# Prompt attention pipeline of phase 1: on-chip buffer tags and the interleaving of prompt pairs, input sums and projection products

A Trainium2 kernel in Tile, reviewed for correctness before it was run.

## The reference

~~~python
import jax, jax.numpy as jnp
from jax import lax
import numpy as np
D_MODEL = 1024
BATCH = 1
SEQ = 256
DEPTH = 2
DEC_BATCH = 1
DEC_SEQ = 2048
PAST_LEN = 512
GRID_W = 64
N_MIXERS = 2
N_CONV_LAYERS = (DEPTH + 1) // 2
N_NA_LAYERS = DEPTH // 2
CONV_WIDTH = D_MODEL
CONV_K = 31
N_HEADS = 16
HEAD_DIM = D_MODEL // N_HEADS
NA_WIDTH = N_HEADS * HEAD_DIM
NA_ROW_WIN = 8
NA_COL_WIN = 16
Q_BLOCK = 128
EPS = 1e-6
NEG_INF = -1e30
kernel_name = 'hybrid_conv_natten_prefix_dit_step'
def rms_norm(x, g):
    x32 = x.astype(jnp.float32)
    y = x32 * lax.rsqrt(jnp.mean(x32 * x32, axis=-1, keepdims=True) + EPS)
    return y.astype(x.dtype) * g
def layer_norm(x, g, b):
    x32 = x.astype(jnp.float32)
    mu = jnp.mean(x32, axis=-1, keepdims=True)
    var = jnp.mean(jnp.square(x32 - mu), axis=-1, keepdims=True)
    return ((x32 - mu) * lax.rsqrt(var + EPS)).astype(x.dtype) * g + b
def ada_params(cvec, w, b):
    m = jax.nn.silu(cvec) @ w + b
    return jnp.split(m, 3, axis=-1)
def modulate(x, g, shift, scale):
    return rms_norm(x, g) * (1 + scale[:, None]) + shift[:, None]
def conv_branch(h, w_in, dw_w, dw_b, ln_g, ln_b, w_out):
    a, b, z = jnp.split(h @ w_in, 3, axis=-1)
    u = a * jax.nn.sigmoid(b)
    u = lax.conv_general_dilated(
        u, dw_w[:, None, :], window_strides=(1,),
        padding=[(CONV_K // 2, CONV_K // 2)],
        dimension_numbers=('NWC', 'WIO', 'NWC'),
        feature_group_count=CONV_WIDTH) + dw_b
    u = layer_norm(u, ln_g, ln_b)
    u = jax.nn.silu(u) * jax.nn.silu(z)
    return u @ w_out
def na_project(h, w_in):
    B, L, _ = h.shape
    q, k, v, z = jnp.split(h @ w_in, 4, axis=-1)
    heads = lambda t: t.reshape(B, L, N_HEADS, HEAD_DIM)
    return heads(q), heads(k), heads(v), z
def context_attention(q, k, v):
    B, L, H, Dh = q.shape
    nb = L // Q_BLOCK
    q = q * (HEAD_DIM ** -0.5)
    qb = q.reshape(B, nb, Q_BLOCK, H, Dh).swapaxes(0, 1)
    def attend(qi):
        s = jnp.einsum('bqhd,bkhd->bhqk', qi, k).astype(jnp.float32)
        p = jax.nn.softmax(s, axis=-1).astype(v.dtype)
        return jnp.einsum('bhqk,bkhd->bqhd', p, v)
    o = lax.map(attend, qb)
    return o.swapaxes(0, 1).reshape(B, L, H * Dh)
def neighbourhood_attention(q, k, v, k_ctx, v_ctx, rpb):
    B, N, H, Dh = q.shape
    rows = N // GRID_W
    kr = min(NA_ROW_WIN, rows)
    kc = NA_COL_WIN
    ncb = GRID_W // kc
    kc2 = 2 * kc
    blk_start = np.clip(np.arange(ncb) * kc - kc // 2, 0, GRID_W - kc2)
    key_col = blk_start[:, None] + np.arange(kc2)[None, :]
    q_col = np.arange(GRID_W).reshape(ncb, kc)
    q_start = np.clip(q_col - kc // 2, 0, GRID_W - kc)
    in_win = (key_col[:, None, :] >= q_start[..., None]) & (key_col[:, None, :] < q_start[..., None] + kc)
    dc_idx = np.clip(key_col[:, None, :] - q_col[..., None] + kc - 1, 0, 2 * kc - 2)
    mask = jnp.asarray(in_win)[:, :, None, :]
    q = q * (HEAD_DIM ** -0.5)
    k_grid = k.reshape(B, rows, GRID_W, H, Dh)
    v_grid = v.reshape(B, rows, GRID_W, H, Dh)
    q_rows = q.reshape(B, rows, ncb, kc, H, Dh).swapaxes(0, 1)
    n_loc = kr * kc2
    def row_block(args):
        r, qb = args
        rs = jnp.clip(r - kr // 2, 0, rows - kr)
        k_rows = lax.dynamic_slice_in_dim(k_grid, rs, kr, axis=1)
        v_rows = lax.dynamic_slice_in_dim(v_grid, rs, kr, axis=1)
        k_blk = k_rows[:, :, key_col]
        v_blk = v_rows[:, :, key_col]
        s_loc = jnp.einsum('bjqhd,brjkhd->bhjqrk', qb, k_blk).astype(jnp.float32)
        dr_idx = rs + jnp.arange(kr) - r + NA_ROW_WIN - 1
        bias = rpb[:, dr_idx][:, :, dc_idx]
        bias = bias.transpose(0, 2, 3, 1, 4).astype(jnp.float32)
        s_loc = jnp.where(mask, s_loc + bias, NEG_INF).reshape(B, H, ncb, kc, n_loc)
        s_ctx = jnp.einsum('bjqhd,blhd->bhjql', qb, k_ctx).astype(jnp.float32)
        p = jax.nn.softmax(jnp.concatenate([s_loc, s_ctx], axis=-1), axis=-1).astype(v.dtype)
        p_loc = p[..., :n_loc].reshape(B, H, ncb, kc, kr, kc2)
        p_ctx = p[..., n_loc:]
        o = (jnp.einsum('bhjqrk,brjkhd->bjqhd', p_loc, v_blk)
             + jnp.einsum('bhjql,blhd->bjqhd', p_ctx, v_ctx))
        return o.reshape(B, GRID_W, H * Dh)
    out = lax.map(row_block, (jnp.arange(rows), q_rows))
    return out.swapaxes(0, 1).reshape(B, N, H * Dh)
def setup_inputs(seed: int = 0) -> dict:
    key = jax.random.key(seed)
    ks = jax.random.split(key, 20)
    f32 = jnp.float32
    nrm = lambda k, shape, s: jax.random.normal(k, shape, f32) * s
    return {
        'x_prompt': nrm(ks[0], (BATCH, SEQ, D_MODEL), 1.0),
        'x_sample': nrm(ks[1], (DEC_BATCH, DEC_SEQ, D_MODEL), 1.0),
        'c': nrm(ks[2], (DEC_BATCH, D_MODEL), 1.0),
        'cache_k': nrm(ks[3], (DEC_BATCH, N_NA_LAYERS, PAST_LEN, N_HEADS, HEAD_DIM), 1.0),
        'cache_v': nrm(ks[4], (DEC_BATCH, N_NA_LAYERS, PAST_LEN, N_HEADS, HEAD_DIM), 1.0),
        'c_ctx': nrm(ks[5], (D_MODEL,), 1.0),
        'norm_g': 1.0 + nrm(ks[6], (DEPTH, D_MODEL), 0.02),
        'ada_w': nrm(ks[7], (DEPTH, D_MODEL, 3 * D_MODEL), 0.5 * D_MODEL ** -0.5),
        'ada_b': nrm(ks[8], (DEPTH, 3 * D_MODEL), 0.02),
        'conv_w_in': nrm(ks[9], (N_CONV_LAYERS, D_MODEL, 3 * CONV_WIDTH), D_MODEL ** -0.5),
        'conv_dw_w': nrm(ks[10], (N_CONV_LAYERS, CONV_K, CONV_WIDTH), CONV_K ** -0.5),
        'conv_dw_b': nrm(ks[11], (N_CONV_LAYERS, CONV_WIDTH), 0.02),
        'conv_ln_g': 1.0 + nrm(ks[12], (N_CONV_LAYERS, CONV_WIDTH), 0.02),
        'conv_ln_b': nrm(ks[13], (N_CONV_LAYERS, CONV_WIDTH), 0.02),
        'conv_w_out': nrm(ks[14], (N_CONV_LAYERS, CONV_WIDTH, D_MODEL), CONV_WIDTH ** -0.5),
        'na_w_in': nrm(ks[15], (N_NA_LAYERS, D_MODEL, 4 * NA_WIDTH), D_MODEL ** -0.5),
        'na_rpb': nrm(ks[16], (N_NA_LAYERS, N_HEADS, 2 * NA_ROW_WIN - 1, 2 * NA_COL_WIN - 1), 0.1),
        'na_w_out': nrm(ks[17], (N_NA_LAYERS, NA_WIDTH, D_MODEL), NA_WIDTH ** -0.5),
        'final_g': 1.0 + nrm(ks[18], (D_MODEL,), 0.02),
    }
def reference(x_prompt, x_sample, c, cache_k, cache_v, c_ctx, norm_g, ada_w, ada_b,
              conv_w_in, conv_dw_w, conv_dw_b, conv_ln_g, conv_ln_b, conv_w_out,
              na_w_in, na_rpb, na_w_out, final_g):
    x = x_prompt
    new_k, new_v = [], []
    for i in range(DEPTH):
        shift, scale, gate = ada_params(c_ctx[None], ada_w[i], ada_b[i])
        h = modulate(x, norm_g[i], shift, scale)
        j = i // N_MIXERS
        if i % N_MIXERS == 0:
            out = conv_branch(h, conv_w_in[j], conv_dw_w[j], conv_dw_b[j],
                              conv_ln_g[j], conv_ln_b[j], conv_w_out[j])
        else:
            q, k, v, z = na_project(h, na_w_in[j])
            new_k.append(k)
            new_v.append(v)
            out = (context_attention(q, k, v) * jax.nn.silu(z)) @ na_w_out[j]
        x = x + gate[:, None] * out
    y_prompt = rms_norm(x, final_g)
    new_cache_k = jnp.stack(new_k, axis=1)
    new_cache_v = jnp.stack(new_v, axis=1)
    x = x_sample
    for i in range(DEPTH):
        shift, scale, gate = ada_params(c, ada_w[i], ada_b[i])
        h = modulate(x, norm_g[i], shift, scale)
        j = i // N_MIXERS
        if i % N_MIXERS == 0:
            out = conv_branch(h, conv_w_in[j], conv_dw_w[j], conv_dw_b[j],
                              conv_ln_g[j], conv_ln_b[j], conv_w_out[j])
        else:
            q, k, v, z = na_project(h, na_w_in[j])
            att = neighbourhood_attention(q, k, v, cache_k[:, j], cache_v[:, j], na_rpb[j])
            out = (att * jax.nn.silu(z)) @ na_w_out[j]
        x = x + gate[:, None] * out
    y_sample = rms_norm(x, final_g)
    return (y_prompt, y_sample, new_cache_k, new_cache_v)
_drawn_inputs = setup_inputs
def setup_inputs(seed=0):
    import zlib
    import numpy as np
    out = dict(_drawn_inputs(seed))
    spreads = {}
    factors = {'cache_k': 5.229,
     'cache_v': 4.376,
     'norm_g': 2.965,
     'conv_dw_b': 8.0,
     'conv_ln_g': 8.0,
     'conv_ln_b': 8.0,
     'na_rpb': 64.0,
     'final_g': 8.202}
    for name, (base, spread) in spreads.items():
        noise = np.random.default_rng([zlib.crc32(name.encode()), seed]).standard_normal(out[name].shape)
        drawn = base * np.exp(spread * noise) if base else spread * noise
        out[name] = __import__('jax').numpy.asarray(drawn.astype(out[name].dtype))
    for name, factor in factors.items():
        out[name] = (out[name] * factor).astype(out[name].dtype)
    return out
~~~

## The kernel before

This version deadlocked:

~~~text
DeadlockException: Deadlock detected!
Tile pa1_v_14603 (needed by I-14604, InstDMACopy from kernel.py::1322) is waiting for a slot of tag 'v' of pool 'pq' (bufs=1); all of that tag's slots are held by pa0_v_14559.
Tile pa2_z_14661 (needed by I-14662, InstDMACopy from kernel.py::1324) is waiting for a slot of tag 'z' of pool 'pq' (bufs=2); all of that tag's slots are held by pa0_z_14561, pa1_z_14605.
Tile pa1_T0_14899 (needed by I-14901, InstMatmult from kernel.py::1347) is waiting for a slot of tag 'tr' of pool 'ps2' (bufs=2); all of that tag's slots are held by pa0_T0_14777, pa0_T1_14778.
Tile pa0_pt0_14787 (needed by I-14788, InstTensorCopy from kernel.py::1353) is waiting for a slot of tag 'pp' of pool 'pq' (bufs=2); all of that tag's slots are held by pa1_p_14642, pa2_p_14731.
Tile pa4_k_14856 (needed by I-14857, InstDMACopy from kernel.py::1315) is waiting for a slot of tag 'k' of pool 'pq' (bufs=1); all of that tag's slots are held by pa3_k_14740.
Tile pa4_qh_14858 (needed by I-14860, InstDMACopy from kernel.py::1320) is waiting for a slot of tag 'qh' of pool 'pq' (bufs=1); all of that tag's slots are held by pa3_qh_14742.
Tile pa4_ql_14859 (needed by I-14862, InstDMACopy from kernel.py::1320) is waiting for a slot of tag 'ql' of pool 'pq' (bufs=1); all of that tag's slots are held by pa3_ql_14743.
Tile pa3_S1_14944 (needed by I-14945, InstMatmult from kernel.py::1636) is waiting for a slot of tag 'S' of pool 'pqs' (bufs=1); all of that tag's slots are held by pa3_S0_14830.
[cut]
~~~

Parts that the change does not touch are left out, as marked.

~~~python
import itertools
from contextlib import ExitStack
import numpy as np
import concourse.bass as bass
import concourse.tile as tile
from concourse import mybir
from concourse._compat import with_exitstack
from concourse.masks import make_identity
F32 = mybir.dt.float32
F32R = mybir.dt.float32r
BF16 = mybir.dt.bfloat16
AF = mybir.ActivationFunctionType
ALU = mybir.AluOpType
AX = mybir.AxisListType
P = 128
D = 1024
NK = D // P
NPR = 256
NSA = 2048
NTOK = NPR + NSA
TAPS = 31
HALF = TAPS // 2
GAP = NPR + HALF + 1
VCOLS = GAP + NSA
EPS = 1e-6
NH = 16
DH = 64
GW = 64
KR = 8
KC = 16
NCTX = 512
LO_AHEAD = 13
POOL_PACE = 1.18
DVE_PACE = 1.1
ADA_TIME = 3.1
ACT_FIRST = 0.5
LN_FIRST = 2
LN_GAP = 66.0
LN_TIMES = (0, 6, 14, 18, 21, 25, 33, 37, 47, 49, 52, 54, 54.1, 60, 62)
ADA_AHEAD = 4.0
ADA_LAG = 3.5
LEAD = 1.9
TMP = 3
WAIT = 3
NEAR = 3
W2_STEPS = 14, 22
START = 45.0
W_START = {1: (0.55, 25.8, 26.6), 0: (26.0, 38.6, 39.5), 2: (36.0, 52.0, 52.6)}
FIRST = {(1, 0): [(32.5, range(4)), (43.4, range(4, 8))], (0, 0): [(44.8, range(4)), (45.5, range(4, 8))]}
ADA_START = {2: (15.2, 18.1, 20.0, 20.6, 22.5), 0: (21.2, 23.9, 25.7, 26.3, 28.0), 3: (26.9, 31.7, 31.8, 33.6, 33.9), 1: (21.0, 34.0, 38.2, 39.0, 39.8, 40.6)}
PREP = [(0, 0, 5.2, 1.4, [(28.0, 4), (41.0, 5)], "ACT", "DVE"), (1, 0, 8.0, 1.4, [(30.0, 4), (42.9, 2), (43.8, 3)], "ACT", "DVE"),
        (1, 2, 11.0, 1.4, [(31.8, 2), (32.7, 2), (45.0, 2), (45.9, 3)], "ACT", "DVE"), (2, 0, 49.0, 1.6, [(54.0, 9)], "DVE", "DVE"), (2, 2, 54.5, 1.6, [(60.0, 9)], "DVE", "DVE")]
FAR = 2.0 ** 99
HALF_SET = 384
FACTORS = "11", "T1", "T2", "22", "T3", "21", "T4"
SUMS_OF_INPUTS = ("11", "21", "22", "T1", "T2", "T3", "T4")
WEIGHTS_AHEAD = {"rest": 6, "values": 2}
BIAS_ROWS = 2 * KR - 1
BIAS_COLS = 2 * KC - 1
BIAS_LEN = (BIAS_ROWS - 1) * BIAS_COLS + 48
RPB_PAD = 256
RPB_PITCH = NH * BIAS_ROWS * BIAS_COLS + 2 * RPB_PAD
KEY_ROWS = [(0, 11), (4, 15), (12, 15), (20, 12)]
CW = 8
JFIRST = [0, 1, 3, 4]
JKIND = [0, 1, 1, 2]
JBIAS = [16, 8, 8, 0]
GKIND = [0, 1, 1, 2]
class Kern:
    def __init__(self, ctx, tc, io):
# ... lines 71 to 74 left out
        self.cp = ctx.enter_context(tc.tile_pool(name="consts", bufs=1))
        self.dr = ctx.enter_context(tc.tile_pool(name="scratch", bufs=1, space=bass.MemoryType.DRAM))
        d = lambda name, shape: self.dr.tile(shape, F32, name=name, tag=name)
# ... lines 78 to 101 left out
    def t4(self, dt, name, shape=None):
        return self.sp.tile(shape or [P, NK, P], dt, tag="t4", name=name)
    def st(self, dt, name, shape):
        return self.sp.tile(shape, dt, tag="st", name=name)
    def slot(self, dt, name, shape, late=True):
        return (self.lp if late else self.rp).tile(shape, dt, tag="slot", name=name, bufs=4 if late else 3)
    def mm_bank(self, name, tag="mm"):
        return self.ps.tile([P, 512], F32, tag=tag, name=name, bufs=2)
# ... lines 110 to 113 left out
    def constants(self):
        nc, cp, io = self.nc, self.cp, self.io
        self.ident = cp.tile([P, P], F32, tag="ident", name="ident")
        make_identity(nc, self.ident)
        self.ones = cp.tile([P, P], F32, tag="ones", name="ones")
        nc.vector.memset(self.ones, 1.0 / D)
        self.mhalf = cp.tile([P, 1], F32, tag="mhalf", name="mhalf")
        nc.vector.memset(self.mhalf, -0.5)
        c = self.vectors("cond", [io["c_ctx"], io["c"][0]], lambda rows: nc.scalar.activation(rows, rows, AF.Silu))()
        self.cs = cp.tile([P, NK, 32], F32, tag="cs", name="cs")
        nc.vector.memset(self.cs, 0.0)
        nc.vector.tensor_copy(self.cs[:, :, 0:2], c.rearrange("p g k -> p k g"))
        self.sel = cp.tile([P, 2], F32, tag="sel", name="sel")
        nc.vector.tensor_reduce(out=self.sel, in_=self.ident.rearrange("p (j x) -> p x j", x=32)[:, 0:2], axis=AX.X, op=ALU.add)
    def vectors(self, name, srcs, change=None):
# ... lines 129 to 139 left out
        def columns():
# ... lines 141 to 144 left out
            vecs = self.cp.tile([P, nr // NK, NK], F32, tag=name, name=name)
# ... lines 146 to 148 left out
    def more_constants(self):
# ... lines 150 to 155 left out
        self.shift = [cp.tile([P, 2, NK], F32, tag=f"shift{i}", name=f"shift{i}") for i in range(2)]
        self.gs = [cp.tile([P, 2, NK], F32, tag=f"gs{i}", name=f"gs{i}") for i in range(2)]
        yield
    def conv_constants(self):
# ... lines 160 to 162 left out
        self.carry = self.up.tile([P, NK, 2, HALF + 1], F32, tag="carry", name="carry", bufs=1)
# ... lines 164 to 168 left out
        self.dw = self.up.tile([P, NK, TAPS], F32, tag="dw", name="dw", bufs=1)
# ... lines 170 to 173 left out
        self.ws = self.up.tile([P, NK, HALF + 1], F32, tag="ws", name="ws", bufs=1)
# ... lines 175 to 178 left out
    def ada_chunk(self, i, c, late=True, early=False):
# ... lines 180 to 185 left out
        pm = self.pc.tile([P, 1024], F32, tag="acc", name=f"ada_ps{i}_{c}")[:, :512] if early else self.mm_bank(f"ada_ps{i}_{c}")
# ... lines 187 to 217 left out
    def rms_scale(self, xt, name):
        nc = self.nc
        junk = self.st(BF16, name + "_sq", [P, D])
        r = self.sm.tile([P, 1], F32, tag="r", name=name + "_r")
# ... lines 222 to 229 left out
    def unit_rms_steps(self, xt, name, square=None, scale=None):
        nc = self.nc
        junk = self.st(BF16, name + "_sq", [P, D])
        r = self.sm.tile([P, 1], F32, tag="r", name=name + "_r")
# ... lines 234 to 251 left out
    def modulated_steps(self, xts, layer, g, hi, lo, c0, name, rest, on_act=False, flush=(), wide=False):
# ... lines 253 to 255 left out
        for k in range(NK):
            pt = self.pc.tile([P, 1024], F32, tag="acc", name=f"{name}_t{k}") if wide and k % 3 == 2 else self.mm_bank(f"{name}_t{k}", "tr")
            for i, xt in enumerate(xts):
                nc.tensor.transpose(pt[:, i * P : i * P + P], xt[:, k * P : k * P + P], self.ident)
            h = self.xp.tile([P, n], F32, tag="h", name=f"{name}_h{k}", bufs=2) if layer else self.st(F32, f"{name}_h{k}", [P, n])
# ... lines 261 to 286 left out
    def raw(self, src, shape, name, hold=False):
        t = self.sp.tile(shape, F32, tag="raw", name=name)
# ... lines 289 to 306 left out
    def conv_layer(self, part_a, part_b):
# ... lines 308 to 311 left out
        A, B = [], []
# ... lines 313 to 319 left out
        for s in range(2 * NK):
# ... lines 321 to 334 left out
            def start(st=st, chunk=chunk, ct=ct, width=width):
                u = st["u"] = self.up.tile([P, 2, width], F32, tag="u", name=f"u{chunk}_{ct}", bufs=3)
# ... lines 337 to 425 left out
            def scaled(j, st=st, ct=ct, chunk=chunk, nh=nh):
                t = st["t", j] = self.up.tile([P, nh], F32, tag="tmp" if j else "side", name=f"cv{chunk}_{ct}_p{j}", bufs=TMP if j else 4)
# ... lines 428 to 430 left out
            def difference(b, st=st, ct=ct, chunk=chunk, nh=nh):
                odd, even = st["u"][:, 0], st["u"][:, 1]
                if b:
                    n = nh + HALF - 1
                    st["d", 1] = self.up.tile([P, n], F32, tag="diff", name=f"cv{chunk}_{ct}_d", bufs=1)
# ... lines 436 to 440 left out
            def tap(b, j, st=st, ct=ct, chunk=chunk, nh=nh):
                d = st["d", b][:, j : j + nh]
                w = self.dw[:, ct, 2 * j + b : 2 * j + b + 1]
                if j == 0:
                    st["acc", b] = self.pc.tile([P, 1024], F32, tag="acc", name=f"cv{chunk}_{ct}_{b}")[:, :nh]
# ... lines 446 to 448 left out
            def join(b, st=st, ct=ct, chunk=chunk, nh=nh):
                t = st["y", b] = st["t", 0] if b else self.up.tile([P, nh], F32, tag="side", name=f"cv{chunk}_{ct}_s", bufs=4)
# ... lines 451 to 482 left out
        def load_rows(i):
# ... lines 484 to 488 left out
            for u in range(n // P):
                x[i, u] = room[:, u] if i else self.up.tile([P, GAP + 1024 + HALF + 1], F32, tag="u", name=f"x_{src}{u}", bufs=3)[:, :D]
# ... lines 491 to 541 left out
        for j, (i, c) in enumerate([(0, 4), (0, 5)] + [(1, c) for c in range(6)]):
            g = self.ada_chunk(i, c)
            t = begin[NK + 1 + j] - ADA_TIME if j < NK - 1 else begin[2 * NK - 1] + 0.0102 * 2 * sum(b[2] for b in part_b)
            for dt in (-ADA_AHEAD, 0, 0.1, ADA_TIME - 0.5, ADA_TIME + ADA_LAG, ADA_TIME + ADA_LAG + 1.2)[: 6 if c < 4 else 5]:
                at(t + dt, step_of(g))
        for i, (load, rms, first, every, gap) in enumerate(((begin[3], begin[3] + 14, begin[3] + 26, 3.0, 30), (begin[7] + 3, begin[7] + 14, begin[8] - 7.6, 1.2, 9.6))):
            src, t0, n = part_b[i]
# ... lines 549 to 577 left out
    def norm_stages(self, src, t0, y, room=None, wide=False, early=False):
        nc = self.nc
        nm = f"ln_{src}{t0}"
        bank = lambda t: self.mm_bank(nm + t, "tr") if room or early else self.pc.tile([P, 512], F32, tag="ln", name=nm + t, bufs=2)
        if room:
            v, z = room[:2]
        elif wide:
            v, z = self.t4(F32, nm + "_v"), self.sp.tile([P, NK, P], F32, tag="raw", name=nm + "_z")
        else:
            v, z = (self.xp.tile([P, NK, P], F32, tag="ln", name=nm + t, bufs=5) for t in ("_v", "_z"))
# ... lines 588 to 593 left out
        def total(x, name):
            t = self.sm.tile([P, P], F32, tag="s", name=f"{nm}_{name}")
# ... lines 596 to 608 left out
        else:
            sq = [room[2] if room else self.pc.tile([P, NK, P], F32, tag="sq", name=nm + "_q", bufs=1)]
# ... lines 611 to 620 left out
        rs = self.sm.tile([P, 1], F32, tag="r", name=nm + "_rs")
        nc.vector.tensor_scalar(out=rs, in0=pv[:, 0:1], scalar1=EPS, scalar2=None, op0=ALU.add)
        nc.gpsimd.tensor_tensor(out=rs, in0=rs, in1=self.mhalf, op=ALU.pow)
        dg = self.sm.tile([P, P], F32, tag="s", name=nm + "_dg")
# ... lines 625 to 640 left out
        yield
        yh, yl = room[3:] if room else (self.t4(F32R, nm + t) for t in ("_yh", "_yl"))
        self.round_pool(yh, z)
        self.rest_pool(yl, z, yh)
        y.append((yh, yl))
    def conv_norm(self, src, t0, room=None):
        y = []
        for _ in self.norm_stages(src, t0, y, room):
            pass
        return y[0]
    def out_weight(self, w, name, res):
# ... lines 652 to 662 left out
    def conv_out(self, w, blocks, ready, res=None):
# ... lines 664 to 672 left out
        for src, t0, n in blocks:
# ... lines 674 to 677 left out
            for s in range(0, n, 256):
                xts = []
                for u in range(2):
                    a = t0 + s + u * P
                    prefetch()
                    yh, yl = ready.pop(0)
                    xt = self.xp.tile([P, D], F32, tag="ln", name=f"x1_{src}{a}", bufs=5)
                    nc.sync.dma_start(xt, self.tok_rows(src, a, P))
                    for h in range(2):
                        cs = slice(h * 512, h * 512 + 512)
                        pm = self.mm_bank(f"co_{src}{a}_{h}")
                        for k in range(NK):
                            nc.tensor.matmul(pm, yh[:, k, :], wh[k][:, cs], start=k == 0, stop=False)
                            nc.tensor.matmul(pm, yh[:, k, :], wl[k][:, cs], start=False, stop=False)
                            nc.tensor.matmul(pm, yl[:, k, :], wh[k][:, cs], start=False, stop=k == NK - 1)
                        o = self.st(F32, f"co_o{src}{a}_{h}", [P, 512])
                        with self.tc.high_priority():
# ... lines 695 to 703 left out
    def conv_out_pipeline(self, w, blocks, ready, ahead, res):
        nc = self.nc
        wh, wl = w
        tiles = [(b, s) for b in blocks for s in range(0, b[2], P)]
        names = [(b[0], b[1] + s) for b, s in tiles] + list(ahead)
        norms, out, x1, prep = {}, {}, {}, []
        for i, y in enumerate(ready):
# ... lines 711 to 717 left out
        def quarter(i, h, q, pm):
            yh, yl = out[i][0]
            cs = slice(h * 512, h * 512 + 512)
            for k in range(4 * q, 4 * q + 4):
                nc.tensor.matmul(pm, yh[:, k, :], wh[k][:, cs], start=k == 0, stop=False)
                nc.tensor.matmul(pm, yh[:, k, :], wl[k][:, cs], start=False, stop=False)
            for k in range(4 * q, 4 * q + 4):
                nc.tensor.matmul(pm, yl[:, k, :], wh[k][:, cs], start=False, stop=k == NK - 1)
        def residual(i, h, pm):
            src, a = names[i]
# ... lines 728 to 735 left out
        for i in range(len(tiles) + 2):
            src, a = names[i]
            run = i < len(tiles)
            if run:
                x1[i] = self.t4(F32, f"x1_{src}{a}", [P, D]) if i < 2 else self.xp.tile([P, D], F32, tag="ln", name=f"x1_{src}{a}", bufs=5)
# ... lines 741 to 786 left out
        for g in prep:
            for _ in g:
                pass
        return [out[i][0] for i in range(len(tiles), len(names))]
    def store_x1(self, i, name, x1, tiles, prep, res):
# ... lines 792 to 806 left out
    def input_sums(self, t0, res):
        nc, n = self.nc, HALF_SET
        h = {x: self.hb.tile([P, 2, NK // 2, n], F32R, tag=x, name=f"hb{t0}_{x}", bufs=1) for x in SUMS_OF_INPUTS}
        res.append((t0, h))
        for u in range(n // P):
            both = []
            for half in range(2):
                a = t0 + half * n + u * P
                nm = f"hb{a}"
                xt = self.xp.tile([P, D], F32, tag="ln", name=f"x1r_s{a}", bufs=4)
# ... lines 817 to 821 left out
                for kk in range(2):
# ... lines 823 to 825 left out
                    for k in range(4 * kk, 4 * kk + 4):
                        of = dict(scale=self.gs[1][:, 1, k : k + 1], bias=self.shift[1][:, 1, k : k + 1])
                        nc.scalar.activation(f[:, k], pt[:, (k % 4) * P : (k % 4 + 1) * P], AF.Identity, **of)
                both.append((f[:, :4], f[:, 4:]))
                yield
# ... lines 831 to 854 left out
    def weight_sums(self, srcs, shape, pool, nm):
        nc = self.nc
        raws = []
        for i, src in enumerate(srcs):
            t = pool.tile([P, NK * P], F32, tag="raw", name=f"{nm}_r{i}", bufs=4)
# ... lines 860 to 867 left out
        def temps(i):
            if n == 512:
                if i % 2 == 0:
                    self.pair = self.two(self.sp.tile([P, 2] + shape[1:], F32, tag="raw", name=f"{nm}_s{i}"))
                return self.pair[i % 2]
            return self.sp.tile(shape, F32, tag="raw", name=f"{nm}_s{i}")
# ... lines 874 to 896 left out
        yield split(a22, False)
    def in_turn(self, groups, ahead):
        todo = [(g, i) for g in groups for i in range(7)]
        made, loaded = [], 0
# ... lines 901 to 906 left out
        for at, (g, i) in enumerate(todo):
            while len(made) <= min(at + ahead, len(todo) - 1):
                j = len(made)
                load(j // 7 + 1)
# ... lines 911 to 916 left out
    def rest_group(self, t0, h, pair, part, pool):
# ... lines 918 to 925 left out
        def product(i, w):
# ... lines 927 to 933 left out
            tile = lambda tag: pool.tile([P, n], F32, tag=tag, name=f"{nm}_{tag}", bufs=2)
            self.combine(i, pm, kept, tile, put, scale)
        kept = {}
        return {"w": self.weight_sums(srcs, [P, 4, P], pool, nm), "product": product}
    def combine(self, i, pm, kept, tile, put, scale=None):
        nc = self.nc
# ... lines 940 to 973 left out
    def product_bank(self, name, n=512):
        self.turn = (self.turn + 1) % sum(bufs for _, bufs in self.pm)
        at = self.turn
        for pool, bufs in self.pm:
            if at < bufs:
                return pool.tile([P, n], F32, tag="pm", name=name, bufs=bufs)
# ... lines 980 to 1006 left out
    def value_group(self, t0, h, g, pool):
# ... lines 1008 to 1018 left out
        def product(i, w):
# ... lines 1020 to 1028 left out
            tile = lambda tag: pool.tile([P, nu * 256], F32, tag=tag, name=f"{nm}_{tag}", bufs=1)
            self.combine(i, pm, kept, tile, put)
        kept = {}
        return {"w": self.weight_sums(srcs, [P, 4, 256], pool, nm), "product": product}
    def rest_sums(self, block, pool):
        groups = [self.rest_group(*block, pair, part, pool) for pair in range(NK // 2) for part in (1, 0, 3)]
        return self.in_turn(groups, WEIGHTS_AHEAD["rest"])
    def value_sums(self, block, pool):
        return self.in_turn([self.value_group(*block, g, pool) for g in range(2)], WEIGHTS_AHEAD["values"])
    def spread_bias(self):
        src = self.io["rpb_pad"]
        n = src.shape[0]
        dst = self.rpb_d.rearrange("q x -> (q x)")
        to = bass.AP(dst.tensor, dst.offset, [[16 * RPB_PITCH + BIAS_COLS, 8], [RPB_PITCH + 1, 16], [1, n]])
        self.nc.scalar.dma_start(to, bass.AP(src.tensor, src.offset, [[0, 8], [0, 16], [1, n]]))
    def bias_rows(self, h):
        src = self.rpb_d.rearrange("q x -> (q x)")
        off = RPB_PAD + (h * BIAS_ROWS + KR - 1 - 4) * BIAS_COLS + KC - 1 - 16
        return bass.AP(src.tensor, src.offset + off, [[RPB_PITCH, P], [1, BIAS_LEN]])
    def na_values(self, blocks, then):
        nc, io = self.nc, self.io
        w_in = io["na_w_in"][0]
        def weights(c):
            wh, wl = [], []
            for q in range(2):
                nm = f"wv{c}_{q}_{blocks[0][0]}{blocks[0][1]}"
                r0 = q * (D // 2)
                c0 = 2 * D + c * 256
# ... lines 1057 to 1060 left out
            return wh, wl
        ahead = weights(0)
        for c in range(D // 256):
            wh, wl = ahead
            if c + 1 < D // 256:
                ahead = weights(c + 1)
            else:
                then()
# ... lines 1069 to 1078 left out
    def na_rest(self, blocks):
# ... lines 1080 to 1083 left out
        weight = lambda ct, part: self.weight(w_in, part * D + ct * P, f"ni{blocks[0][0]}{blocks[0][1]}_{ct}_{part}")
        ahead = weight(*todo.pop(0))
        yield
        for ct in range(NK):
            rows = slice(ct * P, ct * P + P)
            for part in order(ct):
                w = ahead
                if todo:
                    ahead = weight(*todo.pop(0))
                for src, t0, n, hi, lo in blocks:
                    nm = f"ni_{ct}_{part}_{src}{t0}"
# ... lines 1095 to 1139 left out
    def masked_bias(self):
        nc = self.nc
        masks = self.mb.tile([P, 3, 3, 480], BF16, tag="mask", name="masks", bufs=1)
        work = lambda name: self.mb.tile([P, 480], F32, tag="bias", name=name, bufs=4)
# ... lines 1144 to 1148 left out
        for h in range(NH):
            raw = self.xp.tile([P, BIAS_LEN], F32, tag="ln", name=f"rb{h}", bufs=5)
# ... lines 1151 to 1162 left out
    def windows(raw, at, R):
        ap = raw[:, at : at + 1]
        return bass.AP(ap.tensor, ap.offset, [ap.ap[0], [CW, 4], [BIAS_COLS, R], [1, CW]])
    def out_queue(self, own):
        return own if self.tail else self.nc.sync
    def store_q(self, dst, rows, src, t0, n, f):
        nc = self.nc
# ... lines 1170 to 1207 left out
    def context_keys(self):
# ... lines 1209 to 1211 left out
        for u in range(NCTX // P):
            t = self.xp.tile([P, D], F32, tag="ln", name=f"ck{u}", bufs=4)
# ... lines 1214 to 1224 left out
    def context_values(self):
        nc = self.nc
        src = self.io["cache_v"][0, 0].rearrange("(u t) h d -> u t h d", t=P)
        for u in range(NCTX // P):
            raw = self.xp.tile([P, NH, DH], F32, tag="ln", name=f"cv{u}", bufs=4)
            nc.sync.dma_start(raw, src[u])
            for i in range(2):
                hs = slice(8 * i, 8 * i + 8)
                v = self.xp.tile([P, 8, 2, DH], F32R, tag="ln", name=f"cv{u}_{i}", bufs=4)
# ... lines 1234 to 1237 left out
    def gated_weights(self):
        nc = self.nc
        work = lambda name: self.xp.tile([P, D], F32, tag="ln", name=name, bufs=4)
        gate = self.spread_row(work("gate1"), self.gate_d[1, 1])
        for k in range(NK):
# ... lines 1243 to 1245 left out
            for i in range(2):
                cs = slice(512 * i, 512 * i + 512)
                t, hi = (self.st(dt, f"w2_{k}{i}{s}", [P, 512]) for dt, s in ((F32, "t"), (F32R, "h")))
                self.gated(t, hi, t.bitcast(F32R), raw[:, cs], gate[:, cs])
                nc.sync.dma_start(self.w2_d[0, rows, cs], hi.bitcast(F32))
# ... lines 1251 to 1256 left out
    def prompt_out(self, pool, ps):
        nc, io = self.nc, self.io
        T = lambda tag, dt, n, bufs, name="": pool.tile([P, n], dt, tag=tag, name=f"po_{tag}{name}", bufs=bufs)
        gate = self.spread_row(T("gate", F32, D, 1), self.gate_d[1, 0])
        y, x = [], []
        for k in range(NK):
            t = pool.tile([P, 2, NPR], F32R, tag="y", name=f"po_y{k}", bufs=NK)
# ... lines 1264 to 1266 left out
        def weights(h, k):
# ... lines 1268 to 1272 left out
            return hi, lo
        ahead = [weights(*todo.pop(0)) for _ in range(2)]
        for u in range(2):
            x.append(T("x", F32, D, 2, str(u)))
            nc.sync.dma_start(x[u], self.x1_d[u * P : u * P + P, :])
        yield
        for h in range(2):
            cs = slice(h * 512, h * 512 + 512)
            pm = [ps.tile([P, 512], F32, tag="po", name=f"po_{h}{u}", bufs=2) for u in range(2)]
            for k in range(NK):
                wh, wl = ahead.pop(0)
                for u in range(2):
                    yh, yl = (y[k][:, s, u * P : u * P + P] for s in range(2))
                    nc.tensor.matmul(pm[u], yh, wh, start=k == 0, stop=False)
                    nc.tensor.matmul(pm[u], yh, wl, start=False, stop=False)
                    nc.tensor.matmul(pm[u], yl, wh, start=False, stop=k == NK - 1)
                yield
                if todo:
                    ahead.append(weights(*todo.pop(0)))
                yield
            for u in range(2):
# ... lines 1294 to 1300 left out
        yield
    def prompt_attention(self, pool, ps):
        gens = [self.prompt_pair(pool, ps, ct) for ct in range(NK)]
        for i in range(NK + 6):
            for k in range(6, -1, -1):
# ... lines 1306 to 1308 left out
    def prompt_pair(self, pool, ps, ct):
        nc = self.nc
        nm, h = f"pa{ct}", 2 * ct
        T = lambda tag, shape, dt, bufs=2: pool.tile(shape, dt, tag=tag, name=f"{nm}_{tag}", bufs=bufs)
        rows = slice(ct * P, ct * P + P)
        k = T("k", [P, 2, NPR], F32R, 1)
        nc.sync.dma_start(k.bitcast(F32), self.ks_d[h : h + 2, :, :, 0:NPR].rearrange("h s d t -> (s d) h t"))
        q, ql = (T(t, [P, 2, NPR], F32R, 1) for t in ("qh", "ql"))
        for t, d in ((q, self.qh_d), (ql, self.ql_d)):
            src = d[rows, 0:NPR].rearrange("(e d) t -> d e t", e=2)
            for half in range(2):
                nc.sync.dma_start(t[half * DH : half * DH + DH].bitcast(F32), src)
        v = T("v", [P, 2, 4, DH], F32R, 1)
        nc.sync.dma_start(v.bitcast(F32), self.vp_d[:, h : h + 2].rearrange("(u t) h s d -> t u (h s) d", t=P))
        z = T("z", [P, NPR], F32)
        nc.sync.dma_start(z, self.zn_d[rows, 0:NPR])
        yield
        m = self.sm.tile([P, 8], F32, tag="m", name=nm + "_m")
        pp = lambda name, dt: pool.tile([P, 4, NPR], dt, tag="pp", name=f"{nm}_{name}", bufs=2)
        p = pp("p", F32)
        for e in range(2):
            S = ps.tile([P, 512], F32, tag="S", name=f"{nm}_S{e}", bufs=1)
            for u in range(2):
                cs = slice(u * P, u * P + P)
                self.scores(S[:, u * NPR : (u + 1) * NPR], q[:, e, cs], ql[:, e, cs], k[:, e])
            nc.vector.tensor_reduce(out=m[:, 2 * e : 2 * e + 2], in_=S.rearrange("p (x k) -> p x k", x=2), axis=AX.X, op=ALU.min)
            for u in range(2):
                x = 2 * e + u
                nc.scalar.activation(p[:, x], S[:, u * NPR : u * NPR + NPR], AF.Exp, scale=-1.0, bias=m[:, x : x + 1], accum_out=m[:, 4 + x : 5 + x])
            yield
        nc.vector.reciprocal(m[:, 4:8], m[:, 4:8])
# ... lines 1340 to 1343 left out
        for e, t in enumerate(ts):
            for u in range(2):
                for kc in range(2):
                    nc.tensor.transpose(t[:, (2 * kc + u) * P : (2 * kc + u + 1) * P], p[:, 2 * e + u, kc * P : kc * P + P], self.ident)
        pt = []
        for e, t in enumerate(ts):
            x = pp(f"pt{e}", F32R)
            pt.append(x.rearrange("p (s k) q -> p s k q", s=2))
            flat = x.rearrange("p (s k) q -> p s (k q)", s=2)
            nc.scalar.copy(flat[:, 0], t)
            self.rest_dve(flat[:, 1], t, flat[:, 0])
        yield
        o = ps.tile([P, 2, NPR], F32, tag="O", name=nm + "_O", bufs=1)
        for e in range(2):
            for s in range(2):
                for kc in range(2):
                    w = v[:, kc, 2 * e : 2 * e + 2].rearrange("p s d -> p (s d)")
                    nc.tensor.matmul(o[:, e], w, pt[e][:, s, kc], start=s + kc == 0, stop=s + kc == 2)
        yield
        of = T("of", [P, NPR], F32)
        for e in range(2):
            own, other = (slice(DH, P), slice(0, DH)) if e else (slice(0, DH), slice(DH, P))
            nc.scalar.copy(of[own], o[other, e])
            nc.vector.tensor_tensor(out=of[own], in0=o[own, e], in1=of[own], op=ALU.add)
        nc.vector.tensor_tensor(out=z, in0=of, in1=z, op=ALU.mult)
        yield
        yh, yl = (T(x, [P, NPR], F32R, 1) for x in ("yh", "yl"))
        self.round_pool(yh, z)
        self.rest_pool(yl, z, yh)
        for s, y in enumerate((yh, yl)):
            nc.sync.dma_start(self.yp_d[ct, s], y.bitcast(F32))
    @staticmethod
    def mixed(a, b, n):
        due = 0
        for _ in a:
# ... lines 1379 to 1385 left out
    @staticmethod
    def weave(main, side, n):
        due = 0
        for _ in main:
            due += n
            while due >= 1:
                next(side, None)
                due -= 1
    def phase1(self):
        tc = self.tc
        E = mybir.EngineType
        psum = lambda name: tc.tile_pool(name=name, bufs=1, space=bass.MemoryType.PSUM)
        with ExitStack() as c:
            late = c.enter_context(ExitStack())
            self.rp = late.enter_context(tc.tile_pool(name="rp", bufs=1, side="right"))
            self.sp = Tagged(c.enter_context(tc.tile_pool(name="sp", bufs=1)), {"t4": 8, "raw": 2, "st": 6})
            self.sm = c.enter_context(tc.tile_pool(name="sm", bufs=3))
            banks = c.enter_context(ExitStack())
            self.ps = banks.enter_context(psum("ps"))
            early = c.enter_context(ExitStack())
            self.lp = early.enter_context(tc.tile_pool(name="lp", bufs=1))
            with tc.tile_pool(name="convp", bufs=2) as self.up, tc.tile_pool(name="acc", bufs=2, space=bass.MemoryType.PSUM) as self.pc:
# ... lines 1408 to 1414 left out
                for _ in self.out_weight(self.io["conv_w_out"][0], "co", w):
                    pass
            self.xp = early.enter_context(tc.tile_pool(name="extra", bufs=1))
            norms = early.enter_context(ExitStack())
            self.pc = norms.enter_context(psum("lnps"))
            A, B, C = [], [], []
            rest = [("s", 512, 512), ("s", 1024, 512), ("s", 1536, 512)]
            with tc.manual_schedule(engines={E.PE}):
                ready = self.conv_out_pipeline(w, [("p", 0, 256), ("s", 0, 512)], self.ready, [("s", 512), ("s", 640)], A)
            out = self.conv_out(w, rest, ready)
            own = self.na_rest(A)
            with tc.tile_pool(name="mb", bufs=1, side="right") as self.mb:
                side = self.mixed(out, self.masked_bias(), 1.4)
                self.weave(itertools.islice(own, 7), side, 4.8)
                for _ in side:
                    pass
            early.close()
            self.hb = c.enter_context(tc.tile_pool(name="hb", bufs=1))
            extra = c.enter_context(ExitStack())
            self.xp = extra.enter_context(tc.tile_pool(name="extra2", bufs=1))
            side = self.input_sums(512, B)
            self.weave(itertools.chain(own, self.na_values(A, lambda: None)), side, 3)
            for _ in side:
                pass
            late.close()
            banks.close()
            self.ps = c.enter_context(psum("ps2"))
            right = lambda name: tc.tile_pool(name=name, bufs=1, side="right")
            def bank_pool(stack, name, bufs):
                self.pm.append((stack.enter_context(psum(name)), bufs))
            with ExitStack() as s:
                bank_pool(s, "pm", 6)
                wr = s.enter_context(right("wr"))
                side = itertools.chain(self.context_keys(), self.gated_weights(), self.context_values())
                self.weave(self.rest_sums(B[0], wr), side, 0.4)
                for _ in side:
                    pass
            self.pm.clear()
            prompt = c.enter_context(ExitStack())
            pq = prompt.enter_context(tc.tile_pool(name="pq", bufs=2))
            pa = self.prompt_attention(pq, prompt.enter_context(tc.tile_pool(name="pqs", bufs=1, space=bass.MemoryType.PSUM, side="right")))
            with ExitStack() as s:
                bank_pool(s, "pm2", 2)
                wv = s.enter_context(right("wv"))
                side = itertools.chain(self.input_sums(1280, C), pa)
                self.weave(self.value_sums(B[0], wv), side, 1.2)
            self.pm.clear()
            with ExitStack() as s:
                bank_pool(s, "pm3", 4)
                wr = s.enter_context(right("wr2"))
                products = self.rest_sums(C[0], wr)
                self.weave(itertools.islice(products, 42), side, 2)
                for _ in side:
                    pass
                prompt.close()
                extra.close()
                self.tail = True
                with right("po") as po, psum("pops") as pps:
                    side = self.prompt_out(po, pps)
                    self.weave(products, side, 1)
                    for _ in side:
                        pass
            self.pm.clear()
            self.start_attention()
            with ExitStack() as s:
                bank_pool(s, "pm5", 3)
                wv = s.enter_context(right("wv2"))
                for _ in self.value_sums(C[0], wv):
                    pass
    def start_attention(self):
        self.ep = self.ctx.enter_context(self.tc.tile_pool(name="ep", bufs=1, side="right"))
# ... lines 1486 to 1503 left out
    def T(self, tag, shape, dt, name):
        if tag in self.early:
            return self.ep.tile(shape, dt, tag=tag, name=name, bufs=self.early[tag])
        return self.sp.tile(shape, dt, tag=tag, name=name)
    def phase2(self):
        tc = self.tc
        with ExitStack() as c:
            bufs = {"w2": 4, "ckr": 8 - NEAR, "cvr": 8 - NEAR, "pt": 2, "st": 4, "y": 14, "x": 3, "row": 1, "vl": 3, "z": 3, "p": 3}
            self.sp = Tagged(c.enter_context(tc.tile_pool(name="ap", bufs=1)), bufs)
            self.sm = c.enter_context(tc.tile_pool(name="asm", bufs=6))
            self.ps = c.enter_context(tc.tile_pool(name="aps", bufs=1, space=bass.MemoryType.PSUM))
            self.fg = None
            E = mybir.EngineType
            c.enter_context(tc.manual_schedule(engines={E.PE, E.DVE}))
            self.attention()
    def bank(self, tag, name, bufs, n=512):
        return self.ps.tile([P, n], F32, tag=tag, name=name, bufs=bufs)
# ... lines 1521 to 1581 left out
    def load_head(self, hd):
        nc, T, h, G, b = self.nc, self.T, hd.h, hd.G, hd.b
        nm = f"a{G}_{h}"
        a = NPR + G * 512
        n = hd.n
        rows = slice(h // 2 * P, h // 2 * P + P)
# ... lines 1588 to 1593 left out
        k = T("kt", [P, R * GW], F32R, nm + "_k")
        ka = NPR + r0 * GW
        nc.sync.dma_start(k.bitcast(F32), self.ks_d[h][:, :, ka : ka + R * GW].rearrange("s d t -> (s d) t"))
        hd.k = k.rearrange("p (r c) -> p r c", c=GW)
# ... lines 1598 to 1601 left out
    def load_rest(self, hd):
        nc, T, G, b, n = self.nc, self.T, hd.G, hd.b, hd.n
        nm = f"a{G}_{hd.h}"
        a = NPR + G * 512
        rows = slice(hd.h // 2 * P, hd.h // 2 * P + P)
        hd.v = T("vl", [P, 8, 2, DH], F32R, nm + "_v")
# ... lines 1608 to 1637 left out
    def sample_unit(self, hd, j):
        nc, T, h, b, G = self.nc, self.T, hd.h, hd.b, hd.G
        nm = f"sa{G}_{h}_{j}"
        R = KEY_ROWS[G][1]
        nl = 32 * R
        cs = slice(j * P, j * P + P)
        S = self.bank("S", nm + "_S", 2, 1024)
# ... lines 1645 to 1650 left out
        m = self.sm.tile([P, 8], F32, tag="m", name=nm + "_m")
# ... lines 1652 to 1694 left out
    def head_out(self, hd):
        nc, T, grp, n, o = self.nc, self.T, hd.grp, hd.n, hd.o
        own, other = (slice(DH, P), slice(0, DH)) if hd.b else (slice(0, DH), slice(DH, P))
        nm = f"{hd.G}_{hd.h}"
        if hd.b == 0:
            grp["of"] = T("st", [P, n], F32, nm + "_of")
        of = grp["of"]
        t = T("st", [P, n], F32, nm + "_t")
        nc.scalar.copy(t[own], o[other, :n])
        add = lambda: nc.vector.tensor_tensor(out=of[own], in0=o[own, :n], in1=t[own], op=ALU.add)
        self.put_off(1, add)
        ct = hd.h // 2
# ... lines 1707 to 1709 left out
        def gate():
            zv = sz.rearrange("p (r j c) -> p j r c", j=4, c=16)
            fv = of.rearrange("p (a b q) -> p a b q", a=2, b=2)
            for j in range(4):
                ov = fv[:, j // 2, 1 - j % 2].rearrange("p (r c) -> p r c", c=16)
                nc.gpsimd.tensor_tensor(out=zv[:, j], in0=ov, in1=zv[:, j], op=ALU.mult)
        def split(u):
            nt = n // P
            if ct % 4 == 0 and u == 0:
# ... lines 1719 to 1721 left out
                grp["y"] = [tuple(T("y", [P, 4, P], F32R, f"{nm}_y{i}{s}") for s in "hl") for i in range(nt)]
            yh, yl = grp["y"][u]
            f = sz[:, u * P : u * P + P]
            self.round_pool(yh[:, ct % 4], f)
            self.rest_pool(yl[:, ct % 4], f, yh[:, ct % 4])
            if ct % 4 == 3 and u == nt - 1:
                self.chunks.append(self.out_group(grp))
# ... lines 1729 to 1740 left out
    def out_group(self, grp):
# ... lines 1742 to 1747 left out
        out = self.io["y_sample"][0]
        base = NPR + G * 512
        o0 = G * 512
        def residual(u):
# ... lines 1752 to 1764 left out
        if G == 0:
            for _ in range(WAIT):
                yield True
        for u, (yh, yl) in enumerate(grp["y"]):
            nm = f"o{hg}_{G}_{u}"
            rows = slice(base + u * P, base + u * P + P)
# ... lines 1771 to 1773 left out
            for h in range(2):
# ... lines 1775 to 1778 left out
                for k in range(4):
                    nc.tensor.matmul(pm, yh[:, k, :], wh[:, k], start=k == 0, stop=False)
                    nc.tensor.matmul(pm, yh[:, k, :], wl[:, k], start=False, stop=False)
                    nc.tensor.matmul(pm, yl[:, k, :], wh[:, k], start=False, stop=k == 3)
                    if k == 1:
                        yield True
# ... lines 1785 to 1791 left out
    def out_halves(self, grp, w, base):
# ... lines 1793 to 1800 left out
        for i, (h, u) in enumerate(todo):
            if i + 1 < len(todo):
                xs.append(residual(*todo[i + 1]))
            x, rows, cs = xs[i]
            yh, yl = grp["y"][u]
            self.evacuate()
            nm = f"o0_{G}_{u}_{h}"
            pm = self.bank("mm", nm, 1)
            wh, wl = w[h]
            for k in range(4):
                nc.tensor.matmul(pm, yh[:, k, :], wh[:, k], start=k == 0, stop=False)
                nc.tensor.matmul(pm, yh[:, k, :], wl[:, k], start=False, stop=False)
                nc.tensor.matmul(pm, yl[:, k, :], wh[:, k], start=False, stop=k == 3)
                if k == 1:
                    yield True
# ... lines 1816 to 1849 left out
class Tagged:
    def __init__(self, pool, bufs):
        self.pool, self.bufs = pool, bufs
    def tile(self, shape, dt, tag, name):
        return self.pool.tile(shape, dt, tag=tag, name=name, bufs=self.bufs[tag])
# ... lines 1855 to 1875 left out
_INS = ["x_prompt", "x_sample", "c", "cache_k", "cache_v", "c_ctx", "norm_g", "ada_w", "ada_b", "conv_w_in", "conv_dw_w",
        "conv_dw_b", "conv_ln_g", "conv_ln_b", "conv_w_out", "na_w_in", "na_w_out", "final_g"]
_OUTS = [("y_prompt", (1, NPR, D)), ("y_sample", (1, NSA, D)), ("new_cache_k", (1, 1, NPR, NH, DH)), ("new_cache_v", (1, 1, NPR, NH, DH))]
# ... lines 1879 to 1883 left out
def kernel(**inputs):
# ... lines 1885 to 1889 left out
    io = {n[3:]: nc.dram_tensor(n, a.shape, mybir.dt.from_np(a.dtype), kind="ExternalInput").ap() for n, a in arrays.items()}
    for n, shape in _OUTS:
        io[n] = nc.dram_tensor(f"out_{n}", shape, F32, kind="ExternalOutput").ap()
# ... lines 1893 to 1897 left out
~~~

## The change

The prompt attention runs as eight staggered head-pair generators. The change removes the slot cycle that stopped the build by giving the probabilities `p` and their transposes `pt` separate tags. The extra space is paid for by one `z` slot and by letting `yh` and `yl` share the two `of` slots. The weaving is also rearranged: the second set's input sums advance alongside the value products with some prompt steps mixed in, and they are drained before the remaining projections read them.

~~~diff
--- before.py
+++ after.py
@@ -1319,14 +1319,13 @@
             for half in range(2):
                 nc.sync.dma_start(t[half * DH : half * DH + DH].bitcast(F32), src)
         v = T("v", [P, 2, 4, DH], F32R, 1)
         nc.sync.dma_start(v.bitcast(F32), self.vp_d[:, h : h + 2].rearrange("(u t) h s d -> t u (h s) d", t=P))
-        z = T("z", [P, NPR], F32)
+        z = T("z", [P, NPR], F32, 1)
         nc.sync.dma_start(z, self.zn_d[rows, 0:NPR])
         yield
         m = self.sm.tile([P, 8], F32, tag="m", name=nm + "_m")
-        pp = lambda name, dt: pool.tile([P, 4, NPR], dt, tag="pp", name=f"{nm}_{name}", bufs=2)
-        p = pp("p", F32)
+        p = T("p", [P, 4, NPR], F32, 1)
         for e in range(2):
             S = ps.tile([P, 512], F32, tag="S", name=f"{nm}_S{e}", bufs=1)
             for u in range(2):
                 cs = slice(u * P, u * P + P)
@@ -1346,9 +1345,9 @@
                 for kc in range(2):
                     nc.tensor.transpose(t[:, (2 * kc + u) * P : (2 * kc + u + 1) * P], p[:, 2 * e + u, kc * P : kc * P + P], self.ident)
         pt = []
         for e, t in enumerate(ts):
-            x = pp(f"pt{e}", F32R)
+            x = pool.tile([P, 4, NPR], F32R, tag="pt", name=f"{nm}_pt{e}", bufs=2)
             pt.append(x.rearrange("p (s k) q -> p s k q", s=2))
             flat = x.rearrange("p (s k) q -> p s (k q)", s=2)
             nc.scalar.copy(flat[:, 0], t)
             self.rest_dve(flat[:, 1], t, flat[:, 0])
@@ -1359,16 +1358,16 @@
                 for kc in range(2):
                     w = v[:, kc, 2 * e : 2 * e + 2].rearrange("p s d -> p (s d)")
                     nc.tensor.matmul(o[:, e], w, pt[e][:, s, kc], start=s + kc == 0, stop=s + kc == 2)
         yield
-        of = T("of", [P, NPR], F32)
+        of = T("of", [P, NPR], F32, 2)
         for e in range(2):
             own, other = (slice(DH, P), slice(0, DH)) if e else (slice(0, DH), slice(DH, P))
             nc.scalar.copy(of[own], o[other, e])
             nc.vector.tensor_tensor(out=of[own], in0=o[own, e], in1=of[own], op=ALU.add)
         nc.vector.tensor_tensor(out=z, in0=of, in1=z, op=ALU.mult)
         yield
-        yh, yl = (T(x, [P, NPR], F32R, 1) for x in ("yh", "yl"))
+        yh, yl = (pool.tile([P, NPR], F32R, tag="of", name=f"{nm}_{x}", bufs=2) for x in ("yh", "yl"))
         self.round_pool(yh, z)
         self.rest_pool(yl, z, yh)
         for s, y in enumerate((yh, yl)):
             nc.sync.dma_start(self.yp_d[ct, s], y.bitcast(F32))
@@ -1424,9 +1423,9 @@
             out = self.conv_out(w, rest, ready)
             own = self.na_rest(A)
             with tc.tile_pool(name="mb", bufs=1, side="right") as self.mb:
                 side = self.mixed(out, self.masked_bias(), 1.4)
-                self.weave(itertools.islice(own, 7), side, 4.8)
+                self.weave(itertools.islice(own, 7), side, 4)
                 for _ in side:
                     pass
             early.close()
             self.hb = c.enter_context(tc.tile_pool(name="hb", bufs=1))
@@ -1451,21 +1450,23 @@
                     pass
             self.pm.clear()
             prompt = c.enter_context(ExitStack())
             pq = prompt.enter_context(tc.tile_pool(name="pq", bufs=2))
-            pa = self.prompt_attention(pq, prompt.enter_context(tc.tile_pool(name="pqs", bufs=1, space=bass.MemoryType.PSUM, side="right")))
+            pa = map(bool, self.prompt_attention(pq, prompt.enter_context(tc.tile_pool(name="pqs", bufs=1, space=bass.MemoryType.PSUM, side="right"))))
             with ExitStack() as s:
                 bank_pool(s, "pm2", 2)
                 wv = s.enter_context(right("wv"))
-                side = itertools.chain(self.input_sums(1280, C), pa)
-                self.weave(self.value_sums(B[0], wv), side, 1.2)
+                ahead = self.input_sums(1280, C)
+                self.weave(self.value_sums(B[0], wv), self.mixed(ahead, pa, 0.5), 2)
+                for _ in ahead:
+                    pass
             self.pm.clear()
             with ExitStack() as s:
                 bank_pool(s, "pm3", 4)
                 wr = s.enter_context(right("wr2"))
                 products = self.rest_sums(C[0], wr)
-                self.weave(itertools.islice(products, 42), side, 2)
-                for _ in side:
+                self.weave(itertools.islice(products, 42), pa, 2)
+                for _ in pa:
                     pass
                 prompt.close()
                 extra.close()
                 self.tail = True
~~~

## The check

The check is the build for the chip, then a run in the instruction-level simulator with its race detector on. The run must end, and the outputs must be finite and agree with the reference within bounds. The ways it can end:

A. it passes
B. a data race: two accesses to the same memory (SBUF, PSUM or DRAM) that nothing orders, a PSUM bank conflict among them
C. a semaphore race: a wait that different increments can meet, or an increment or clear that is not ordered with a wait and can change what the wait sees
D. deadlock or hang: instructions wait on each other for ever, whether the build finds the cycle, the simulator stops, or the run times out
E. NaN or inf turns up in an output or on the way
F. wrong values: finite, but they differ from the reference by more than the check allows
G. a read of memory that was never written or still holds another tile's data, or an access out of bounds
H. the build refuses the kernel: no space, an operand or instruction that the hardware rules do not allow, or a check of the builder such as low-precision accumulation
I. the chip stops the program with an error

## The review, before the run

**Old cycle.** `p` and `pt` shared tag `pp` with two slots. `pa1_p` and `pa2_p` held both, so `pa0_pt0` waited for pair 1's transposes. Those waited for the two `tr` banks, which pair 0 held until its `pt` copies. With `p` (one slot) and `pt` (two slots) apart, `pt0` and `pt1` of pair 0 find free slots at once, so this cycle is gone.

**New slot orders, tag by tag.** Oldest pairs step first (`range(6, -1, -1)`).
- `k`, `qh`, `ql` (1 each): the next load waits for the previous pair's second score step. Nothing in that step needs the next load.
- `S` (1): first writes run S0, S1 of pair 0, then S0, S1 of pair 1. Pair 1 may hold `S` while its exponentials wait for `p`, but pair 0 needs no more `S` by then.
- `p` (1): freed by the previous pair's transposes, which need only `tr`.
- `pt` (2): freed by the previous pair's `O` matmuls, which need `v` and the single `O` bank.
- `of` (2): the order is of0, yh0, yl0, of1. `yl0` takes of0's slot after the `z` product. `of1` takes yh0's slot after its subtraction and store.
- `z` (1) and `v` (1): a load may be recorded early, but it waits only on an older pair.
- `m` has three slots from `sm`, also in pair order.

Every wait points to an older pair or to an earlier stage of the same pair, so the pairs alone cannot form a cycle.

**Shared `tr` banks.** Input-sum transposes now mix with pair steps. Input sums can wait for the single-slot `hb` tags, which the value products release. Nothing visible makes value products depend on pairs or input sums, except possibly the `sp` tags `raw`, `t4` and `st` in hidden lines. The older weave already had that sharing.

**Generators.** `map(bool, ...)` has no `close`, so dropping the mixed generator cannot end `pa`. `ahead` is held by name and drained before `rest_sums(C[0], wr)`, so C's sums are recorded before they are read. `for _ in pa` drains the pairs before `prompt.close()`.

**Space.** `pq` before: 8 KB for `k`, `qh`, `ql` and `v`, plus `z` 2, `pp` 8, `of` 2, `yh`+`yl` 2, which is 22 KB per partition. After: 8 + 1 + 4 + 8 + 2 = 23 KB. One more KB must fit beside `hb`, `extra2` and `wv` or `wr2`. The careful savings suggest it was budgeted, but the total is not visible. PSUM is unchanged: `tr` 2, `S` and `O` 2, `pm3` 4 make eight banks.

**Types and shapes.** `yh` and `yl` keep `[P, NPR]` F32R, and `pt` keeps its shape. The `T(...)` arguments match its signature. No arithmetic changes. Tile orders the reuse of `of` slots against the DMA stores. The 4.8 to 4 change only moves work into the following drain.

**Least trusted place: the stage count of `prompt_attention`.**
- The old message numbers `pa0_T0` 14777, after `pa3_k` 14740 and before `pa3_S0` 14830. Pair 0's transposes therefore run in round 4.
- That implies a yield in the hidden lines between `reciprocal` and the transposes.
- Counting the score loop's two yields, a pair then has eight segments: load, S0, S1, normalise, transpose, O, `of`, and `yh`/`yl` with the stores.
- The driver shows lags 0 to 6 and `NK + 6` rounds. If its hidden body makes one `next` per lag, the last segment never runs, `yp_d` is never written, and `prompt_out` reads NaN.
- If lag 6 drains the generator, all is well. The old version stopped at build, so its run could not have shown this.

The hidden driver body may handle the tail, and the visible change itself closes the known cycle, so passing remains the single likeliest result.

Chances: A 43%, B 4%, C 1%, D 14%, E 15%, F 4%, G 9%, H 9%, I 1%.

Forecast: A

## The result

The version produced NaN or inf.

~~~text
NonfiniteError: yp_d_77 has 65536 nan elements, 100%
~~~

## The repair

A later version passed the same check. Against the failing version:

~~~diff
--- before.py
+++ after.py
@@ -1295,20 +1295,20 @@
             yield
         fg = self.spread_row(T("gate", F32, D, 1, "g"), io["final_g"])
         for u in range(2):
             r = self.rms_scale(x[u], f"po_n{u}")
             nc.vector.scalar_tensor_tensor(out=x[u], in0=x[u], scalar=r, in1=fg, op0=ALU.mult, op1=ALU.mult)
             nc.gpsimd.dma_start(io["y_prompt"][0, u * P : u * P + P, :], x[u])
         yield
     def prompt_attention(self, pool, ps):
         gens = [self.prompt_pair(pool, ps, ct) for ct in range(NK)]
-        for i in range(NK + 6):
-            for k in range(6, -1, -1):
+        for i in range(NK + 7):
+            for k in range(7, -1, -1):
                 if 0 <= i - k < NK:
                     next(gens[i - k], None)
                     yield
     def prompt_pair(self, pool, ps, ct):
         nc = self.nc
         nm, h = f"pa{ct}", 2 * ct
         T = lambda tag, shape, dt, bufs=2: pool.tile(shape, dt, tag=tag, name=f"{nm}_{tag}", bufs=bufs)
         rows = slice(ct * P, ct * P + P)
         k = T("k", [P, 2, NPR], F32R, 1)
~~~

## Why

**The fault.** The driver of the prompt attention resumes each pair one time too few. In the failing version it reads `for i in range(NK + 6):` and `for k in range(6, -1, -1):`, with `next(gens[i - k], None)` under `if 0 <= i - k < NK:`. The repair's context lines show that body. For a given pair, each lag `k` from 0 to 6 occurs exactly once, so each generator gets seven `next` calls.

**Segments in a pair.** `prompt_pair` passes a printed yield six times: once after the loads, twice in the score loop, and once each after the `pt` copies, the `O` matmuls and the `z` product. A seventh lies in the four lines left out after `nc.vector.reciprocal(m[:, 4:8], m[:, 4:8])`.

The earlier deadlock message shows this seventh yield. Rounds step the oldest pair first. Pair 3 loads in round 3 (`pa3_k_14740`), and its first scores follow in round 4 (`pa3_S0_14830`). `pa0_T0_14777` lies between them, so pair 0's transposes belong to round 4, its fifth segment. Without the extra yield they would fall in round 3, ahead of `pa3_k_14740`.

Seven yields make eight segments: loads, first scores, second scores, normalising, transposes with `pt`, `O`, `of` with the `z` product, and last `yh`/`yl` with the stores.

**How the message comes about.** After its seventh `next`, a pair is suspended at the yield behind `nc.vector.tensor_tensor(out=z, in0=of, in1=z, op=ALU.mult)`. Nothing resumes it. `for _ in pa:` drains the driver, not the eight generators inside it.

So `nc.sync.dma_start(self.yp_d[ct, s], y.bitcast(F32))` is never traced for any pair. No store exists, the build has nothing to object to, and `yp_d` keeps the simulator's NaN fill.

`prompt_out` fills tiles of `[P, 2, NPR]`, which is 128 × 2 × 256 = 65536 elements. The message, `yp_d_77 has 65536 nan elements, 100%`, fits the part of `yp_d` that belongs to one pair, read whole and never written.

**Where the fault was before.** The driver's two loop lines are the same in the version that deadlocked. The change did not introduce the miscount; it let the build get far enough for the run to show it. The new tags, the shared `of` slots, `map(bool, ...)` and the new weaving have no part in it, and they all remain in the version that passed.

**The repair.** `for k in range(7, -1, -1):` adds the eighth resumption. `for i in range(NK + 7):` adds the round that the last pair needs: pair 7 at lag 7 falls in round 14, the last of 15. Extending only the lags would leave pair 7 without its stores (counted, not run). The eighth `next` runs the last segment and ends the generator, which the `None` default absorbs.

This is a cure: the missing stores now exist, and that version passed the whole check, values included.

**Not settled.** The message does not name the instruction that met the NaN. That it was a load in `prompt_out` rests on the matching size. The text of the hidden yield was not printed.

## On a chip

Yes. No instruction stores the gated prompt attention, so `prompt_out` would multiply whatever `yp_d` held in DRAM by the output weights, and `y_prompt` would be wrong, finite or not. This rests on the code; nothing shown ran on a chip.

## The review in hindsight

The review named the cause and chose another letter. It inferred the hidden yield from the tile numbers, counted eight segments against lags 0 to 6, and wrote: "If its hidden body makes one `next` per lag, the last segment never runs, `yp_d` is never written, and `prompt_out` reads NaN." That is what happened, yet E got 15% and the forecast was A.

The step that went wrong is "The hidden driver body may handle the tail". It set a guess that lag 6 might drain the generator against a finished count. The body was left out, so certainty was not available.

What was printed still leaned one way. Exactly three lines were left out under the `k` loop, and they had to guard `i - k`, advance a generator and yield to the caller. That left little room for a special last lag.

The other ground, that "the visible change itself closes the known cycle", has no bearing on the tail. The review itself noted that the old version had stopped at the build, so no run of that version had tested the driver.

Its finding that the slot orders hold was right: the repaired version keeps them and passed.

## What to carry to other kernels

When a driver steps staggered generators a fixed number of times, compare the `next` calls each one gets with the yields it executes, loops counted, plus one. A generator stepped too few times silently drops its last segment, often the stores, and nothing need fail at the build. When a change removes a deadlock, review the unchanged code behind it as if it were new, because no run of the deadlocked version reached it. Tile numbers in a deadlock message give the trace order and can reveal stage boundaries that the reader cannot see.
